# Start-up rework: conditioning vector spread through PSUM by the tensor engine, first-norm sums moved to the vector engine, modulation columns and loads reordered

A Trainium2 kernel in raw Bass, reviewed for correctness before it was run.

## The reference

~~~python
import jax, jax.numpy as jnp
from jax import lax
import numpy as np
D_MODEL = 1024
BATCH = 1
SEQ = 512
DEPTH = 2
CHUNK = 64
Q_BLOCK = 128
N_MIXERS = 3
D_FF = 2816
EPS = 1e-6
A_HEADS = 8
A_KV_HEADS = 2
A_GROUP = A_HEADS // A_KV_HEADS
A_HEAD_DIM = 128
IDX_HEADS = 8
IDX_DIM = 64
TOPK_MAX = 256
A_SIZES = (A_HEADS * A_HEAD_DIM, A_KV_HEADS * A_HEAD_DIM, A_KV_HEADS * A_HEAD_DIM, IDX_HEADS * IDX_DIM, IDX_DIM, IDX_HEADS)
B_HEADS = 8
B_HEAD_DIM = 128
B_SIZES = (B_HEADS * B_HEAD_DIM, B_HEADS * B_HEAD_DIM, B_HEADS * B_HEAD_DIM, B_HEADS, B_HEADS * B_HEAD_DIM)
C_HEADS = 4
C_KEY_DIM = D_MODEL // 2
C_VAL_DIM = D_MODEL
C_HK = C_KEY_DIM // C_HEADS
C_HV = C_VAL_DIM // C_HEADS
C_GATE_RANK = 16
C_GATE_TAU = 16.0
C_SIZES = (C_KEY_DIM, C_KEY_DIM, C_VAL_DIM, C_VAL_DIM, C_GATE_RANK)
N_A = len(range(0, DEPTH, N_MIXERS))
N_B = len(range(1, DEPTH, N_MIXERS))
N_C = len(range(2, DEPTH, N_MIXERS))
kernel_name = "hybrid_dsa_fox_gla_macaron_adaln"
def split_cols(a, sizes):
    return jnp.split(a, list(np.cumsum(sizes[:-1])), axis=-1)
def rms_norm(x, gain=None):
    xf = x.astype(jnp.float32)
    y = xf * lax.rsqrt(jnp.mean(xf * xf, axis=-1, keepdims=True) + EPS)
    if gain is not None:
        y = y * gain.astype(jnp.float32)
    return y.astype(x.dtype)
def modulate(h, shift, scale):
    return h * (1 + scale[:, None, :]) + shift[:, None, :]
def swiglu(h, w_gu, w_down):
    g, u = jnp.split(h @ w_gu, 2, axis=-1)
    return (jax.nn.silu(g) * u) @ w_down
def to_blocks(a, nb):
    return jnp.moveaxis(a.reshape(a.shape[0], nb, Q_BLOCK, *a.shape[2:]), 1, 0)
def from_blocks(o):
    o = jnp.moveaxis(o, 0, 1)
    return o.reshape(o.shape[0], o.shape[1] * o.shape[2], *o.shape[3:])
def dsa_mixer(h, w_in, q_gain, k_gain, w_out):
    B, S, _ = h.shape
    q, k, v, iq, ik, iw = split_cols(h @ w_in, A_SIZES)
    q = rms_norm(q.reshape(B, S, A_KV_HEADS, A_GROUP, A_HEAD_DIM), q_gain)
    k = rms_norm(k.reshape(B, S, A_KV_HEADS, A_HEAD_DIM), k_gain)
    v = v.reshape(B, S, A_KV_HEADS, A_HEAD_DIM)
    iq = iq.reshape(B, S, IDX_HEADS, IDX_DIM)
    iw = iw * (IDX_HEADS ** -0.5 * IDX_DIM ** -0.5)
    topk = min(TOPK_MAX, S // 4)
    nb = S // Q_BLOCK
    key_pos = jnp.arange(S)
    scale = A_HEAD_DIM ** -0.5
    def block(args):
        qb, iqb, iwb, blk = args
        q_pos = blk * Q_BLOCK + jnp.arange(Q_BLOCK)
        limit = (q_pos // CHUNK + 1) * CHUNK
        admissible = key_pos[None, :] < limit[:, None]
        dots = jax.nn.relu(jnp.einsum('bqhd,bsd->bqhs', iqb, ik))
        score = jnp.einsum('bqh,bqhs->bqs', iwb, dots).astype(jnp.float32)
        score = jnp.where(admissible[None], score, -jnp.inf)
        _, idx = lax.top_k(score, topk)
        valid = idx < limit[None, :, None]
        k_sel = jax.vmap(lambda kb, ib: kb[ib])(k, idx)
        v_sel = jax.vmap(lambda vb, ib: vb[ib])(v, idx)
        logits = jnp.einsum('bqgrd,bqkgd->bqgrk', qb, k_sel).astype(jnp.float32) * scale
        logits = jnp.where(valid[:, :, None, None, :], logits, -jnp.inf)
        p = jax.nn.softmax(logits, axis=-1).astype(v.dtype)
        return jnp.einsum('bqgrk,bqkgd->bqgrd', p, v_sel)
    o = lax.map(block, (to_blocks(q, nb), to_blocks(iq, nb), to_blocks(iw, nb), jnp.arange(nb)))
    return from_blocks(o).reshape(B, S, A_HEADS * A_HEAD_DIM) @ w_out
def fox_mixer(h, w_in, f_bias, q_gain, k_gain, w_out):
    B, S, _ = h.shape
    q, k, v, fz, g = split_cols(h @ w_in, B_SIZES)
    q = rms_norm(q.reshape(B, S, B_HEADS, B_HEAD_DIM), q_gain)
    k = rms_norm(k.reshape(B, S, B_HEADS, B_HEAD_DIM), k_gain)
    v = v.reshape(B, S, B_HEADS, B_HEAD_DIM)
    log_f = jax.nn.log_sigmoid((fz + f_bias).astype(jnp.float32))
    cum = jnp.cumsum(log_f, axis=1)
    cum_keys = jnp.transpose(cum, (0, 2, 1))[:, :, None, :]
    nb = S // Q_BLOCK
    key_pos = jnp.arange(S)
    scale = B_HEAD_DIM ** -0.5
    def block(args):
        qb, cumb, blk = args
        q_pos = blk * Q_BLOCK + jnp.arange(Q_BLOCK)
        causal = key_pos[None, :] <= q_pos[:, None]
        logits = (jnp.einsum('bqhd,bshd->bhqs', qb, k).astype(jnp.float32) * scale
                  + jnp.transpose(cumb, (0, 2, 1))[..., None] - cum_keys)
        logits = jnp.where(causal[None, None], logits, -jnp.inf)
        p = jax.nn.softmax(logits, axis=-1).astype(v.dtype)
        return jnp.einsum('bhqs,bshd->bqhd', p, v)
    o = lax.map(block, (to_blocks(q, nb), to_blocks(cum, nb), jnp.arange(nb)))
    o = from_blocks(o).reshape(B, S, B_HEADS * B_HEAD_DIM)
    return (o * jax.nn.sigmoid(g)) @ w_out
def gla_mixer(h, w_in, w_gate_up, b_gate, o_gain, w_out):
    B, S, _ = h.shape
    q, k, v, r, a_low = split_cols(h @ w_in, C_SIZES)
    log_a = jax.nn.log_sigmoid((a_low @ w_gate_up + b_gate).astype(jnp.float32)) / C_GATE_TAU
    n = S // CHUNK
    def chunks(a, d):
        return jnp.transpose(a.astype(jnp.float32).reshape(B, n, CHUNK, C_HEADS, d), (1, 0, 3, 2, 4))
    qc_all = chunks(q, C_HK) * (C_HK ** -0.5)
    kc_all = chunks(k, C_HK)
    vc_all = chunks(v, C_HV)
    la_all = chunks(log_a, C_HK)
    tri = jnp.tril(jnp.ones((CHUNK, CHUNK), dtype=bool))
    def step(state, inp):
        qc, kc, vc, lac = inp
        b = jnp.cumsum(lac, axis=2)
        diff = b[:, :, :, None, :] - b[:, :, None, :, :]
        decay = jnp.exp(jnp.where(tri[None, None, :, :, None], diff, -jnp.inf))
        attn = jnp.einsum('bhid,bhjd,bhijd->bhij', qc, kc, decay)
        o = (jnp.einsum('bhij,bhjv->bhiv', attn, vc)
             + jnp.einsum('bhid,bhdv->bhiv', qc * jnp.exp(b), state))
        b_last = b[:, :, -1:, :]
        state = (jnp.exp(b_last[:, :, 0, :])[..., None] * state
                 + jnp.einsum('bhjd,bhjv->bhdv', kc * jnp.exp(b_last - b), vc))
        return state, o
    state0 = jnp.zeros((B, C_HEADS, C_HK, C_HV), jnp.float32)
    _, o = lax.scan(step, state0, (qc_all, kc_all, vc_all, la_all))
    o = jnp.transpose(o, (1, 0, 3, 2, 4)).reshape(B, S, C_HEADS, C_HV).astype(h.dtype)
    o = rms_norm(o, o_gain).reshape(B, S, C_VAL_DIM)
    return (o * jax.nn.silu(r)) @ w_out
def setup_inputs(seed: int = 0) -> dict:
    key = jax.random.key(seed)
    ks = jax.random.split(key, 24)
    nrm = lambda k, shape, s: jax.random.normal(k, shape, jnp.float32) * s
    D = D_MODEL
    return {
        "x": nrm(ks[0], (BATCH, SEQ, D), 1.0),
        "c": nrm(ks[1], (BATCH, D), 1.0),
        "mod_w": nrm(ks[2], (DEPTH, D, 9 * D), 0.5 * D ** -0.5),
        "mod_b": nrm(ks[3], (DEPTH, 9 * D), 0.02),
        "ffn1_w_gu": nrm(ks[4], (DEPTH, D, 2 * D_FF), D ** -0.5),
        "ffn1_w_down": nrm(ks[5], (DEPTH, D_FF, D), D_FF ** -0.5),
        "ffn2_w_gu": nrm(ks[6], (DEPTH, D, 2 * D_FF), D ** -0.5),
        "ffn2_w_down": nrm(ks[7], (DEPTH, D_FF, D), D_FF ** -0.5),
        "post_gain": 1.0 + nrm(ks[8], (DEPTH, D), 0.02),
        "dsa_w_in": nrm(ks[9], (N_A, D, sum(A_SIZES)), D ** -0.5),
        "dsa_q_gain": 1.0 + nrm(ks[10], (N_A, A_HEAD_DIM), 0.02),
        "dsa_k_gain": 1.0 + nrm(ks[11], (N_A, A_HEAD_DIM), 0.02),
        "dsa_w_out": nrm(ks[12], (N_A, A_HEADS * A_HEAD_DIM, D), (A_HEADS * A_HEAD_DIM) ** -0.5),
        "fox_w_in": nrm(ks[13], (N_B, D, sum(B_SIZES)), D ** -0.5),
        "fox_f_bias": jax.random.uniform(ks[14], (N_B, B_HEADS), jnp.float32, 1.0, 4.0),
        "fox_q_gain": 1.0 + nrm(ks[15], (N_B, B_HEAD_DIM), 0.02),
        "fox_k_gain": 1.0 + nrm(ks[16], (N_B, B_HEAD_DIM), 0.02),
        "fox_w_out": nrm(ks[17], (N_B, B_HEADS * B_HEAD_DIM, D), (B_HEADS * B_HEAD_DIM) ** -0.5),
        "gla_w_in": nrm(ks[18], (N_C, D, sum(C_SIZES)), D ** -0.5),
        "gla_w_gate_up": nrm(ks[19], (N_C, C_GATE_RANK, C_KEY_DIM), C_GATE_RANK ** -0.5),
        "gla_b_gate": nrm(ks[20], (N_C, C_KEY_DIM), 0.1),
        "gla_o_gain": 1.0 + nrm(ks[21], (N_C, C_HV), 0.02),
        "gla_w_out": nrm(ks[22], (N_C, C_VAL_DIM, D), C_VAL_DIM ** -0.5),
    }
def reference(x, c, mod_w, mod_b, ffn1_w_gu, ffn1_w_down, ffn2_w_gu, ffn2_w_down, post_gain,
              dsa_w_in, dsa_q_gain, dsa_k_gain, dsa_w_out,
              fox_w_in, fox_f_bias, fox_q_gain, fox_k_gain, fox_w_out,
              gla_w_in, gla_w_gate_up, gla_b_gate, gla_o_gain, gla_w_out):
    cond = jax.nn.silu(c)
    for i in range(DEPTH):
        mod = cond @ mod_w[i] + mod_b[i]
        sh1, sc1, g1, sh2, sc2, g2, sh3, sc3, g3 = jnp.split(mod, 9, axis=-1)
        h = modulate(rms_norm(x), sh1, sc1)
        x = x + 0.5 * g1[:, None, :] * swiglu(h, ffn1_w_gu[i], ffn1_w_down[i])
        h = modulate(rms_norm(x), sh2, sc2)
        kind, j = i % N_MIXERS, i // N_MIXERS
        if kind == 0:
            y = dsa_mixer(h, dsa_w_in[j], dsa_q_gain[j], dsa_k_gain[j], dsa_w_out[j])
        elif kind == 1:
            y = fox_mixer(h, fox_w_in[j], fox_f_bias[j], fox_q_gain[j], fox_k_gain[j], fox_w_out[j])
        else:
            y = gla_mixer(h, gla_w_in[j], gla_w_gate_up[j], gla_b_gate[j], gla_o_gain[j], gla_w_out[j])
        x = x + g2[:, None, :] * y
        h = modulate(rms_norm(x), sh3, sc3)
        x = x + 0.5 * g3[:, None, :] * swiglu(h, ffn2_w_gu[i], ffn2_w_down[i])
        x = rms_norm(x, post_gain[i])
    return x
_drawn_inputs = setup_inputs
def setup_inputs(seed=0):
    import zlib
    import numpy as np
    out = dict(_drawn_inputs(seed))
    spreads = {}
    factors = {'dsa_q_gain': 8.0, 'dsa_k_gain': 8.0, 'fox_q_gain': 21.596, 'fox_k_gain': 8.0}
    for name, (base, spread) in spreads.items():
        noise = np.random.default_rng([zlib.crc32(name.encode()), seed]).standard_normal(out[name].shape)
        drawn = base * np.exp(spread * noise) if base else spread * noise
        out[name] = __import__('jax').numpy.asarray(drawn.astype(out[name].dtype))
    for name, factor in factors.items():
        out[name] = (out[name] * factor).astype(out[name].dtype)
    return out
~~~

## The kernel before

This version passed the check below.

Parts that the change does not touch are left out, as marked.

~~~python
from contextlib import ExitStack
import concourse.bass as bass
from concourse import mybir
from concourse.alu_op_type import AluOpType as ALU
F32 = mybir.dt.float32
F32R = mybir.dt.float32r
BF16 = mybir.dt.bfloat16
ACT = mybir.ActivationFunctionType
P = 128
D = 1024
SEQ = 512
KT = D // P
NB = SEQ // P
D_FF = 2816
FF_TILES = D_FF // P
THIRDS = [(0, 8), (8, 8), (16, FF_TILES - 16)]
EPS = 1e-6
HEADS = 8
KV_HEADS = 2
GROUP = HEADS // KV_HEADS
HD = 128
IDX_HEADS = 8
IDX_DIM = 64
CHUNK = 64
EARLY = 6
TOPK = 128
MASKED = -1e30
OUTSIDE = -2e38
TAKEN = -3e38
RING = 4
MOD_COLS = 9 * D // P
MOD_FIRST = 2 * KT
MOD_SLOTS = 8
MOD_RING = 4
NCOL = 2 * MOD_COLS + 2 * KT + 5
GAIN_AT = 2 * MOD_COLS
HEAD_AT = GAIN_AT + 2 * KT
BOFF = [0, 128, 384, 768]
KEYS = 1280
TOFF = [0, 512, 896, 1152]
FFN_UNITS = 2 * FF_TILES + 3 * KT
DSA_UNITS = 5 + 2 * KV_HEADS + HEADS + KT
FOX_UNITS = 1 + 4 * HEADS + KT
FFN_BASE = [0, FFN_UNITS + DSA_UNITS, 2 * FFN_UNITS + DSA_UNITS, 3 * FFN_UNITS + DSA_UNITS + FOX_UNITS]
DSA_BASE = FFN_UNITS
FOX_BASE = 3 * FFN_UNITS + DSA_UNITS
UNITS = 4 * FFN_UNITS + DSA_UNITS + FOX_UNITS
def first_tile(t):
    return KT * (1 - t % 2) + t // 2
FFN_TILES = [MOD_FIRST, MOD_FIRST + 48, MOD_FIRST + 96, 2 * MOD_COLS]
def third_units(f, t):
    base = FFN_BASE[f] + sum(2 * THIRDS[u][1] + KT for u in range(t))
    return base, base + 2 * THIRDS[t][1]
def up_tiles(f, t, pair):
    if f == 3 or t == 2:
        return range(0)
# ... lines 57 to 64 left out
def build(nc, xt, cvec, columns, mod_t, w_units, out):
    ctx = ExitStack()
    with ctx:
        def sb(name, shape, dt=F32):
            return ctx.enter_context(nc.sbuf_tensor(name, shape, dt))
        def sem(name):
            return ctx.enter_context(nc.semaphore(name))
# ... lines 72 to 111 left out
        ARENA = 6400
# ... lines 113 to 127 left out
        ikd = piece(4864, SEQ)
        dsa_k = piece(5376, 2 * SEQ).rearrange("p (t n) -> p t n", t=2)
        dsa_vT = piece(1280, 2 * SEQ).rearrange("p (t n) -> p t n", t=2)
        dsa_S = [piece(KEYS * (1 + n), KEYS) for n in range(4)]
        gain_sum, gain_sq = piece(0, SEQ), piece(SEQ, 2 * SEQ).rearrange("p (t n) -> p t n", t=2)
        fox_qk = piece(0, 2 * SEQ).rearrange("p (t n) -> p t n", t=2)
        fox_vT = piece(1024, SEQ)
        fox_sig = piece(1536, 2 * SEQ).rearrange("p (t n) -> p t n", t=2)
        fox_nb = piece(2560, 2 * SEQ).rearrange("p (t n) -> p t n", t=2)
        fox_S = [piece(3584, KEYS), piece(4864, KEYS)]
        cum = piece(4864, SEQ)
        cum_hi, cum_lo = hid_hi[0:HEADS, KT - 1, :], hid_lo[0:HEADS, KT - 1, :]
        bank = [ctx.enter_context(nc.psum_tensor(f"bank{i}", [P, SEQ], F32)) for i in range(8)]
        first_sq = [sq[:, 0, :], sq[:, 1, :], ssum[:, :]]
        S_BANK, T_BANK, KV_BANK, STAT, RB, MODB, OB, VB = (4, 5), (6, 2), (2, 3), 3, 6, 5, 7, 4
        K_BANK = (2, 6)
        raw_in = [sem(f"raw_in{s}") for s in range(RING)]
        hi_ready, lo_ready, unit_done, evicted = sem("hi_ready"), sem("lo_ready"), sem("unit_done"), sem("evicted")
        x_in = [sem(f"x_in{k}") for k in range(KT)]
        c_in, cols_in, const_ready, bf_ready, cond_ready, one_added = (
            sem("c_in"), sem("cols_in"), sem("const_ready"), sem("bf_ready"), sem("cond_ready"), sem("one_added"))
        first_in = [sem(f"first_in{s}") for s in range(MOD_SLOTS)]
        ring_in = [sem(f"ring_in{s}") for s in range(MOD_RING)]
        mod_done, sq_summed, h_full = sem("mod_done"), sem("sq_summed"), sem("h_full")
        sq_ready, ssum_added, stat_done = sem("sq_ready"), sem("ssum_added"), sem("stat_done")
        var_ready, rstd_ready, root_ready, rb_ready = sem("var_ready"), sem("rstd_ready"), sem("root_ready"), sem("rb_ready")
        normed, h_rounded, h_ready = sem("normed"), sem("h_rounded"), sem("h_ready")
        act_out, hid_rounded, hid_ready = sem("act_out"), sem("hid_rounded"), sem("hid_ready")
        posted = sem("posted")
        linked = sem("linked")
        iq_rounded, ik_rounded, ik_split = sem("iq_rounded"), sem("ik_rounded"), sem("ik_split")
        ik_spread, iw_turned, dots_done, relu_ready, relu_used = (
            sem("ik_spread"), sem("iw_turned"), sem("dots_done"), sem("relu_ready"), sem("relu_used"))
        qk_sq, qk_stat, k_rb, k_ready = sem("qk_sq"), sem("qk_stat"), sem("k_rb"), sem("k_ready")
        v_turned, v_rounded, v_ready = sem("v_turned"), sem("v_rounded"), sem("v_ready")
        q_rounded, q_split, qk_normed, qk_rounded = sem("q_rounded"), sem("q_split"), sem("qk_normed"), sem("qk_rounded")
# ... lines 164 to 173 left out
        def _(sp):
            def load(s, k=KT):
                if s >= RING:
                    sp.wait_ge(lo_ready, s - RING + 1)
                sp.dma_start(wraw[:, s % RING, 0:k, :], w_units[s, :, 0:k * P].rearrange("p (k n) -> p k n", k=k)).then_inc(raw_in[s % RING], 16)
            def first_mod(t):
                if t >= MOD_SLOTS:
                    sp.wait_ge(mod_done, t - MOD_SLOTS + 1)
                sp.dma_start(tile_slot(t), mod_t[first_tile(t), :, :]).then_inc(first_in[t % MOD_SLOTS], 16)
            for k in range(KT):
                sp.dma_start(xT[:, k, :], xt[k, :, :]).then_inc(x_in[k], 16)
            first_mod(0)
            first_mod(1)
            for s in range(RING):
                load(s)
            for t in range(2, MOD_FIRST):
                first_mod(t)
            for f in range(4):
                for t, (f0, k) in enumerate(THIRDS):
                    up, down = third_units(f, t)
                    for s in range(max(up, RING), down):
                        load(s)
                    for s in range(down, down + KT):
                        load(s, k)
                if f == 0:
                    for s in range(DSA_BASE, DSA_BASE + DSA_UNITS):
                        load(s)
                if f == 2:
                    for s in range(FOX_BASE, FOX_BASE + FOX_UNITS):
                        load(s)
            for d in range(KT):
                sp.wait_ge(posted, KT + d + 1)
                sp.dma_start(out[d, :, :], xT[:, d, :]).then_inc(stored, 16)
            sp.wait_ge(stored, 16 * KT)
        @block.gpsimd
        def _(pool):
            pool.memset(ident[:, :], 0.0).then_inc(const_ready, 1)
            pool.memset(causal[:, :], 0.0).then_inc(const_ready, 1)
            pool.memset(ones[:, :], 1.0).then_inc(const_ready, 1)
            pool.memset(minus_half[:, :], -0.5).then_inc(const_ready, 1)
            pool.wait_ge(const_ready, 4)
            pool.affine_select(out=ident[:, :], in_=ident[:, :], compare_op=ALU.not_equal, fill=1.0, base=0,
                               pattern=[[-1, P]], channel_multiplier=1).then_inc(const_ready, 1)
            pool.affine_select(out=causal[:, :], in_=causal[:, :], compare_op=ALU.is_ge, fill=MASKED, base=0,
                               pattern=[[-1, P]], channel_multiplier=1).then_inc(const_ready, 1)
            def fetch(t):
                pool.wait_ge(mod_done, max(t - MOD_RING + 1, MOD_FIRST))
                pool.dma_start(tile_slot(t), mod_t[t, :, :]).then_inc(ring_in[t % MOD_RING], 16)
            def job(j, n, at=0):
# ... lines 223 to 244 left out
            job(2, 8)
            def lo(n):
                pool.wait_ge(hi_ready, n + 1)
                pool.tensor_tensor(wlo[:, n % RING, :, :], wraw[:, n % RING, :, :],
                                   whi[:, n % RING, :, :].bitcast(F32), ALU.subtract).then_inc(lo_ready, 1)
            pool.wait_ge(lo_ready, DSA_BASE + 12)
            for j in range(HEADS):
# ... lines 252 to 272 left out
        NORM_JOB = [0, 1, 5, 6, 7, 8, 17, 18]
        SUMS_BEFORE = [0, 1, 2, 3, 3, 4, 5, 6]
        POST_RB = 4
        ROOTS_BEFORE = [0, 1, 3, 4, 5, 6, 15, 16]
        LAST_UNIT = {st: down + KT + 3 for st, down in (
            (1, third_units(0, 2)[1]), (2, DSA_BASE + 17), (3, third_units(1, 2)[1]), (5, third_units(2, 2)[1]),
            (6, FOX_BASE + 33), (7, third_units(3, 2)[1]))}
        @block.scalar
        def _(act):
            def hi(s, i=0):
                if s >= UNITS:
                    return
                act.wait_ge(raw_in[s % RING], 16 * (s // RING + 1) + 16 * i)
                if s >= RING:
                    act.wait_ge(unit_done, s - RING + 1 + RING * i)
                act.activation(whi[:, s % RING, :, :], wraw[:, s % RING, :, :], ACT.Copy).then_inc(hi_ready, 1)
            def first_square(k):
                act.wait_ge(x_in[k], 16)
                if k >= 3:
                    act.wait_ge(sq_summed, k - 2)
                act.activation(first_sq[k % 3], xT[:, k, :], ACT.Square).then_inc(sq_ready, 1)
            def square(st, d):
                if d == 0:
                    act.wait_ge(stat_done, SUMS_BEFORE[st])
                    act.activation(ssum[:, :], xT[:, 0, :], ACT.Square).then_inc(sq_ready, 1)
                else:
                    if d >= 3:
                        act.wait_ge(ssum_added, 6 * (SUMS_BEFORE[st] - 1) + d - 2)
                    act.activation(sq[:, d % 2, :], xT[:, d, :], ACT.Square).then_inc(sq_ready, 1)
            def round_h(v, layer, which):
                sh = MOD_COLS * layer + 3 * KT * which
                for k in range(KT):
                    act.wait_ge(normed, KT * v + k + 1)
                    act.activation(h_hi[:, k, :], dve_tmp[:, k % 2, :], ACT.Identity, bias=modc[:, sh + k:sh + k + 1],
                                   scale=1.0).then_inc(h_rounded, 1)
            def first_h(k):
                act.wait_ge(normed, k + 1)
                if k >= 2:
                    act.wait_ge(h_ready, k - 1)
                act.activation(sq[:, k % 2, :], dve_tmp[:, k % 2, :], ACT.Identity, bias=modc[:, k:k + 1], scale=1.0)\
                    .then_inc(h_full, 1)
                act.wait_ge(h_full, k + 1)
                act.activation(h_hi[:, k, :], sq[:, k % 2, :], ACT.Copy).then_inc(h_rounded, 1)
            def ffn(f, st):
                for t, (f0, k) in enumerate(THIRDS):
                    up, down = third_units(f, t)
                    def up_body(up, i, h0):
                        for q in range(2):
                            s = up + 2 * q
                            act.wait_ge(unit_done, s + 2 + 4 * i)
                            if s >= 4:
                                act.wait_ge(evicted, s - 2 + 4 * i)
                            act.activation(act_tmp[:, q, :], bank[s % 4][:, :], ACT.Silu).then_inc(act_out, 1)
                            hi(s + 4, i)
                            hi(s + 5, i)
# ... lines 328 to 343 left out
            def gain_square(d):
                if d >= 3:
                    act.wait_ge(gsum_added, d - 2)
                dst = gain_sum if d == 0 else gain_sq[:, d % 2, :]
                act.activation(dst, xT[:, d, :], ACT.Square, scale=gains[:, d:d + 1]).then_inc(gsq_ready, 1)
            def down_stats(down, st):
                for d in range(KT):
                    act.wait_ge(evicted, down + d + 1)
                    square(st, d)
                    if st == 3:
                        gain_square(d)
                    hi(down + d + 4)
            def exps(J, S, b):
                act.wait_ge(negmax_ready, J + 1)
                slot = J % len(S)
                sb_ = S[slot][:, BOFF[b]:BOFF[b] + (b + 1) * P]
                act.activation(sb_, sb_, ACT.Exp, bias=negmax[:, slot, b:b + 1], scale=1.0,
                               accum_out=rowsum[:, slot, b:b + 1]).then_inc(exp_done, 1)
            def round_pt(J, t):
                act.wait_ge(p_turned, NB * J + t + 1)
                if J and t == 0:
                    act.wait_ge(pv_done, J)
                act.activation(pt_hi[:, TOFF[t]:TOFF[t] + (NB - t) * P],
                               bank[T_BANK[t % 2]][:, 0:(NB - t) * P], ACT.Copy).then_inc(pt_rounded, 1)
            act.dma_start(cond[:, :], cvec[0:1, :].broadcast_to([P, D])).then_inc(c_in, 16)
            act.dma_start(cols[:, :], columns[:, :]).then_inc(cols_in, 16)
            act.wait_ge(c_in, 16)
            act.activation(cond[:, :], cond[:, :], ACT.Silu).then_inc(cond_ready, 1)
            for k in range(KT):
                first_square(k)
            hi(0)
            hi(1)
            first_h(0)
            hi(2)
            hi(3)
            for k in range(1, KT):
                first_h(k)
            ffn(0, 1)
            round_h(1, 0, 1)
            U = DSA_BASE
            for n in range(4):
                act.wait_ge(unit_done, U + max(n + 1, 2))
                act.activation(hid_hi[:, n, :], bank[(U + n) % 2][:, :], ACT.Copy).then_inc(iq_rounded, 1)
                hi(U + n + 4)
            for g in range(KV_HEADS):
                act.wait_ge(unit_done, U + 6 + g)
                act.activation(sq[:, g, :], bank[(U + 5 + g) % 2][:, :], ACT.Square).then_inc(qk_sq, 1)
                hi(U + 8 + g)
            act.wait_ge(ik_spread, 32)
            for r, src in ((0, ikx), (64, ikd)):
                act.activation(ik_hi[r:r + 64, :], src[r:r + 64, :], ACT.Copy).then_inc(ik_rounded, 1)
            hi(U + 10)
            def dsa_v_unit(g, n):
                act.wait_ge(unit_done, n + 1)
                act.wait_ge(evicted, n)
                act.activation(dsa_vT[:, g, :], bank[n % 2][:, :], ACT.Copy).then_inc(evicted, 1)
                hi(n + 4)
            dsa_v_unit(0, U + 7)
# ... lines 402 to 408 left out
            for j in range(HEADS):
                if j == 2:
                    for g in range(KV_HEADS):
                        act.wait_ge(qk_normed, g + 1)
                        act.activation(qk[:, g, :], dsa_k[:, g, :], ACT.Copy).then_inc(qk_rounded, 1)
                n = U + 8 + j
                act.wait_ge(unit_done, n + 1)
                act.wait_ge(qk_stat, max(j, 1))
                act.activation(sq[:, j % 2, :], bank[n % 2][:, :], ACT.Square).then_inc(qk_sq, 1)
                if j >= 2:
                    act.wait_ge(q_split, j - 1)
                act.activation(act_tmp[:, j % 2, :], bank[n % 2][:, :], ACT.Copy, scale=head_gain(0))\
                    .then_inc(evicted, 1)
                act.wait_ge(evicted, n + 1)
                act.activation(hid_hi[:, j, :], act_tmp[:, j % 2, :], ACT.Copy).then_inc(q_rounded, 1)
                hi(n + 4)
            dsa_v_unit(1, U + 16)
            for g in range(KV_HEADS):
                act.wait_ge(v_turned, g + 1)
                act.activation(v_hi[:, g, :, :], bank[T_BANK[g]][:, :], ACT.Copy).then_inc(v_rounded, 1)
            for j in range(HEADS + 3):
                for b in range(NB):
# ... lines 431 to 434 left out
                if j >= 3:
                    act.wait_ge(pv_done, j - 2)
                    act.activation(hid_hi[:, j - 3, :], bank[OB][:, :], ACT.Copy).then_inc(hid_rounded, 1)
            down_stats(U + 17, 2)
            round_h(2, 0, 2)
# ... lines 440 to 443 left out
            U = FOX_BASE
# ... lines 445 to 449 left out
            act.wait_ge(ls_ready, 1)
            act.activation(z_small, z_small, ACT.Ln, bias=ones[0:HEADS, 0:1], scale=1.0).then_inc(ls_ready, 1)
            def fox_units(j):
                n = U + 1 + 4 * j
                for q in range(2):
                    act.wait_ge(unit_done, n + q + 1)
                    if q == 0 and j:
                        act.wait_ge(qk_stat, 9 + j)
                    act.activation(act_tmp[:, q, :], bank[(n + q) % 2][:, :], ACT.Square).then_inc(qk_sq, 1)
                    hi(n + q + 4)
                act.wait_ge(nb_done, j + 1)
                act.activation(fox_nb[:, j % 2, :], bank[OB][:, :], ACT.Copy).then_inc(nb_ready, 1)
                act.wait_ge(unit_done, n + 3)
                act.wait_ge(evicted, n + 2)
                act.activation(fox_vT, bank[n % 2][:, :], ACT.Copy).then_inc(evicted, 1)
                for q in range(2):
                    act.wait_ge(qk_normed, 3 + 2 * j + q)
                    act.activation(qk[:, q, :], fox_qk[:, q, :], ACT.Copy).then_inc(qk_rounded, 1)
                act.wait_ge(v_turned, 3 + j)
                act.activation(v_hi[:, j % 2, :, :], bank[VB][:, :], ACT.Copy).then_inc(v_rounded, 1)
                hi(n + 6)
                act.wait_ge(unit_done, n + 4)
# ... lines 472 to 475 left out
            for j in range(HEADS + 1):
                J = HEADS + j
# ... lines 478 to 485 left out
                if j:
                    act.wait_ge(gated, j)
                    act.activation(hid_hi[:, j - 1, :], dve_tmp[:, 1, :], ACT.Copy).then_inc(hid_rounded, 1)
                if j + 1 < HEADS:
                    fox_units(j + 1)
# ... lines 491 to 494 left out
        def _(dve):
            links = [0]
            def link(ins):
                links[0] += 1
                ins.then_inc(linked, 1)
                dve.wait_ge(linked, links[0])
            def lo(s, i=0):
                if s >= UNITS:
                    return
                dve.wait_ge(hi_ready, s + 1 + RING * i)
                dve.tensor_tensor(wlo[:, s % RING, :, :], wraw[:, s % RING, :, :], whi[:, s % RING, :, :].bitcast(F32),
                                  ALU.subtract).then_inc(lo_ready, 1)
            def mod_column(t):
                if t < MOD_FIRST:
                    col = first_tile(t)
                    dve.wait_ge(first_in[t % MOD_SLOTS], 16 * (t // MOD_SLOTS + 1))
                else:
                    col = t
                    dve.wait_ge(ring_in[t % MOD_RING], 16 * ((t - MOD_FIRST) // MOD_RING + 1))
                src = tile_slot(t)
                dve.tensor_tensor_reduce(out=src, in0=src, in1=cond[:, :], scale=1.0, scalar=cols[:, col:col + 1],
                                         op0=ALU.mult, op1=ALU.add, accum_out=modc[:, col:col + 1])\
                    .then_inc(mod_done, 1)
            def add_sq(st, d):
                if 1 <= d <= 6:
                    dve.wait_ge(sq_ready, KT * SUMS_BEFORE[st] + d + 1)
                    if d >= 2:
                        dve.wait_ge(ssum_added, 6 * (SUMS_BEFORE[st] - 1) + d - 1)
                    dve.tensor_tensor(ssum[:, :], ssum[:, :], sq[:, d % 2, :], ALU.add).then_inc(ssum_added, 1)
            def split_roots(j, n):
                dve.wait_ge(rstd_ready, j + 1)
                link(dve.tensor_copy(root[:, j % 2, 0, 0:n], rstd[:, j % 2, 0:n]))
                dve.tensor_tensor(root[:, j % 2, 1, 0:n], rstd[:, j % 2, 0:n], root[:, j % 2, 0, 0:n].bitcast(F32),
                                  ALU.subtract).then_inc(root_ready, 1)
            def spread_rstd(st):
                j = NORM_JOB[st]
                dve.wait_ge(stat_done, SUMS_BEFORE[st] + 1)
                dve.tensor_scalar(var[:, j % 2, 0:NB], bank[OB][:, 0:NB], 1.0 / D, EPS, ALU.mult, ALU.add)\
                    .then_inc(var_ready, 1)
# ... lines 534 to 537 left out
            def spread_both():
                j, n = NORM_JOB[3] % 2, NORM_JOB[4] % 2
                dve.wait_ge(stat_done, 4)
                link(dve.tensor_scalar(gain_sums[:, :], bank[OB][:, NB:2 * NB], 1.0 / D, None, ALU.mult))
                dve.tensor_scalar(var[:, j, 0:NB], bank[OB][:, 0:NB], 1.0 / D, EPS, ALU.mult, ALU.add)\
# ... lines 543 to 546 left out
                link(dve.tensor_tensor(gain_sums[:, :], gain_sums[:, :], rstd[:, j, 0:NB], ALU.mult))
                dve.tensor_scalar(var[:, n, 0:NB], gain_sums[:, :], EPS, None, ALU.add).then_inc(var_ready, 1)
                split_roots(NORM_JOB[3], NB)
                dve.wait_ge(rstd_ready, NORM_JOB[4] + 1)
# ... lines 551 to 553 left out
            def norm(v, st, layer, which, fused=False):
                base = MOD_COLS * layer + 3 * KT * which
                dve.wait_ge(mod_done, base + 2 * KT)
                column = modc[:, base + KT:base + 2 * KT]
                if fused:
# ... lines 559 to 577 left out
            def make_gate(layer, which):
                base = MOD_COLS * layer + 3 * KT * which + 2 * KT
                dve.wait_ge(mod_done, base + KT)
                link(dve.tensor_scalar(gate[:, :], modc[:, base:base + KT], 0.5, None, ALU.mult))
            def add_x(s, d, i, g):
                dve.wait_ge(unit_done, s + 1 + 4 * i)
                dve.scalar_tensor_tensor(out=xT[:, bass.ds(i * 4 + d, 1), :], in0=bank[s % 4][:, :].unsqueeze(1),
                                         scalar=g[:, bass.ds(i * 4 + d, 1)], in1=xT[:, bass.ds(i * 4 + d, 1), :],
                                         op0=ALU.mult, op1=ALU.add).then_inc(evicted, 1)
            def down_stats(down, st, g):
                for d in range(KT):
                    add_x(down + d, d, 0, g)
# ... lines 590 to 593 left out
                            dve.wait_ge(gsum_added, d - 2)
                        dve.tensor_tensor(gain_sum, gain_sum, gain_sq[:, (d - 1) % 2, :], ALU.add)\
                            .then_inc(gsum_added, 1)
                    if d:
                        lo(down + d + 3)
            def ffn(f, st):
                for t, (f0, k) in enumerate(THIRDS):
                    up, down = third_units(f, t)
                    tile0 = HID_BASE[("ffn", f)] + f0
                    pair0 = PAIR_BASE[f] + f0
                    for n in range(k):
                        s, q = up + 2 * n, n % 2
                        for m in up_tiles(f, t, n):
                            mod_column(m)
                        dve.wait_ge(act_out, pair0 + n + 1)
                        dve.tensor_tensor(dve_tmp[:, q, :], act_tmp[:, q, :], bank[(s + 1) % 4][:, :], ALU.mult)\
                            .then_inc(evicted, 2)
                        lo(s + 4)
                        dve.wait_ge(hid_rounded, tile0 + n + 1)
                        dve.tensor_tensor(hid_lo[:, n, :], dve_tmp[:, q, :], hid_hi[:, n, :].bitcast(F32),
                                          ALU.subtract).then_inc(hid_ready, 1)
                        lo(s + 5)
                    if t == 0:
                        make_gate(f // 2, 2 * (f % 2))
                    if t < 2:
                        for d in range(KT):
                            for m in down_tiles(f, t, d):
                                mod_column(m)
                            add_x(down + d, d, 0, gate)
                            lo(down + d + 4)
                    else:
                        down_stats(down, st, gate)
            def post(st, layer):
                spread_rstd(st)
                for d in range(KT):
                    at = KT * layer + d
                    dve.scalar_tensor_tensor(out=xT[:, d, :], in0=xT[:, d, :], scalar=gains[:, at:at + 1],
                                             in1=bank[RB][:, :], op0=ALU.mult, op1=ALU.mult).then_inc(posted, 1)
            def mask_rows(J, S, b, bias, scale):
                dve.wait_ge(s_done, NB * J + b + 1)
                if J >= len(S) and b == 0:
                    dve.wait_ge(p_turned, NB * (J - len(S) + 1))
# ... lines 636 to 652 left out
            def split_pt(J, t):
                dve.wait_ge(pt_rounded, NB * J + t + 1)
                at, w = TOFF[t], (NB - t) * P
                dve.tensor_tensor(pt_lo[:, at:at + w], bank[T_BANK[t % 2]][:, 0:w], pt_hi[:, at:at + w].bitcast(F32),
                                  ALU.subtract).then_inc(pt_ready, 1)
            def split_v(slot, src, n):
                dve.wait_ge(v_rounded, n)
                dve.tensor_tensor(v_lo[:, slot, :, :], src[:, :].rearrange("p (b n) -> p b n", b=NB),
                                  v_hi[:, slot, :, :].bitcast(F32), ALU.subtract).then_inc(v_ready, 1)
            dve.wait_ge(const_ready, 6)
            dve.tensor_copy(ident_r[:, :], ident[:, :])
            dve.tensor_copy(ident_b[:, :], ident[:, :]).then_inc(bf_ready, 1)
            dve.wait_ge(cols_in, 16)
            groups = cols[:, 0:2 * MOD_COLS].rearrange("p (g n) -> p g n", g=6)[:, :, KT:2 * KT]
            dve.tensor_scalar(groups, groups, 1.0, None, ALU.add).then_inc(one_added, 1)
            dve.tensor_scalar(kgain[:, 0:1], head_gain(1), float(HD) ** 0.5, None, ALU.mult)
            dve.tensor_scalar(kgain[:, 1:2], head_gain(3), float(HD) ** 0.5, None, ALU.mult).then_inc(one_added, 1)
            dve.wait_ge(one_added, 2)
            dve.wait_ge(cond_ready, 1)
            mod_column(0)
            mod_column(1)
            spread_rstd(0)
            def first_norm(k):
                dve.wait_ge(mod_done, 2 * k + 2)
                if k >= 2:
                    dve.wait_ge(h_full, k - 1)
                dve.scalar_tensor_tensor(out=dve_tmp[:, k % 2, :], in0=xT[:, k, :], scalar=modc[:, KT + k:KT + k + 1],
                                         in1=bank[RB][:, :], op0=ALU.mult, op1=ALU.mult).then_inc(normed, 1)
            first_norm(0)
            lo(0)
            lo(1)
            for k in range(1, KT):
                mod_column(2 * k)
                mod_column(2 * k + 1)
                first_norm(k)
            ffn(0, 1)
            norm(1, 1, 0, 1)
            U = DSA_BASE
            for n in range(4):
                dve.wait_ge(iq_rounded, n + 1)
                dve.tensor_tensor(hid_lo[:, n, :], bank[(U + n) % 2][:, :], hid_hi[:, n, :].bitcast(F32), ALU.subtract)\
                    .then_inc(evicted, 1)
                lo(U + 4 + n)
            dve.wait_ge(unit_done, U + 5)
            dve.tensor_copy(ikx[0:72, :], bank[(U + 4) % 2][0:72, :]).then_inc(evicted, 1)
            for g in range(KV_HEADS):
                dve.wait_ge(qk_sq, g + 1)
                dve.tensor_scalar(dsa_k[:, g, :], bank[(U + 5 + g) % 2][:, :], kgain[:, 0:1], None, ALU.mult)\
# ... lines 701 to 752 left out
            dve.tensor_scalar(var[:, 1, 0:NB * EARLY], bank[STAT][:, 0:NB * EARLY], 1.0, HD * EPS, ALU.mult,
                              ALU.add).then_inc(var_ready, 1)
            top_k(3, 10, 16)
            dve.wait_ge(qk_stat, 1 + HEADS)
            dve.tensor_scalar(var[:, 0, NB * EARLY:], bank[STAT][:, NB * EARLY:NB * HEADS], 1.0, HD * EPS, ALU.mult,
                              ALU.add).then_inc(var_ready, 1)
            dve.wait_ge(rstd_ready, 4)
            for j in range(HEADS + 3):
# ... lines 761 to 783 left out
                if j >= 3:
                    dve.wait_ge(hid_rounded, HID_BASE["dsa"] + j - 2)
                    dve.tensor_tensor(hid_lo[:, j - 3, :], bank[OB][:, :], hid_hi[:, j - 3, :].bitcast(F32),
                                      ALU.subtract).then_inc(hid_ready, 1)
            dve.wait_ge(mod_done, 6 * KT)
            down_stats(U + 17, 2, modc[:, 5 * KT:6 * KT])
            norm(2, 2, 0, 2)
# ... lines 791 to 798 left out
            U = FOX_BASE
            z, z_small = dve_tmp[0:HEADS, 0, :], dve_tmp[0:HEADS, 1, :]
            dve.wait_ge(unit_done, U + 1)
            dve.memset(sq[0:HEADS, 0, :], 1.0)
            dve.tensor_scalar(z, bank[U % 2][0:HEADS, :], f_bias[:, 0:1], None, ALU.add).then_inc(evicted, 1)
            dve.wait_ge(evicted, U + 1)
            dve.scalar_tensor_tensor(out=z_small, in0=z, scalar=-1.0, in1=z, op0=ALU.mult, op1=ALU.min)\
# ... lines 806 to 837 left out
            for j in range(HEADS + 1):
                J = HEADS + j
# ... lines 840 to 864 left out
                if j + 1 < HEADS:
                    fox_units(j + 1)
            dve.wait_ge(mod_done, MOD_COLS + 6 * KT)
            down_stats(U + 33, 6, modc[:, MOD_COLS + 5 * KT:MOD_COLS + 6 * KT])
            norm(5, 6, 1, 2)
# ... lines 870 to 872 left out
        def _(pe):
# ... lines 874 to 882 left out
            def unit(s, i, dst, K, A_hi, A_lo, free, ready=None):
                pe.wait_ge(lo_ready, s + 1 + RING * i)
                if free > 0 or not isinstance(i, int):
                    pe.wait_ge(evicted, free + RING * i)
                for k in range(K):
                    if ready is not None:
# ... lines 889 to 894 left out
            def pair(s, i, banks, free, v=None):
                pe.wait_ge(lo_ready, s + 2 + RING * i)
                if s > 2 or not isinstance(i, int):
                    pe.wait_ge(evicted, free + RING * i)
                for k in range(KT):
                    if v is not None:
# ... lines 901 to 915 left out
            def stat(st):
# ... lines 917 to 930 left out
                keep_warm(2, st)
                pe.wait_ge(sq_ready, KT * (SUMS_BEFORE[st] + 1))
                for b in range(NB):
                    ins = pe.matmul(bank[OB][:, b:b + 1], sq[:, 1, b * P:(b + 1) * P], ones[:, 0:1], start=False,
                                    stop=True, skip_group_check=True)
                ins.then_inc(stat_done, 1)
                keep_warm(8, st)
                pe.wait_ge(root_ready, ROOTS_BEFORE[st] + 1)
                spread(bank[POST_RB if st == 3 else RB], NORM_JOB[st], 0).then_inc(rb_ready, 1)
                if st == 3:
                    keep_warm(8)
# ... lines 942 to 982 left out
                for t in range(NB):
                    cols_ = slice(TOFF[t], TOFF[t] + (NB - t) * P)
                    for n, (V, PT) in enumerate(((v_hi, pt_hi), (v_hi, pt_lo), (v_lo, pt_hi))):
                        ins = pe.matmul(bank[OB][:, t * P:SEQ], V[:, v, t, :], PT[:, cols_], start=(t == n == 0),
                                        stop=(t == NB - 1 and n == 2))
                ins.then_inc(pv_done, 1)
            def score(dst, q_hi, q_lo, k_hi, k_lo, last):
                pe.matmul(dst, q_hi, k_hi, start=True, stop=False)
                pe.matmul(dst, q_hi, k_lo, start=False, stop=False)
                return pe.matmul(dst, q_lo, k_hi, start=False, stop=last)
            def first_stat():
                pe.wait_ge(const_ready, 6)
                for k in range(KT):
                    pe.wait_ge(sq_ready, k + 1)
                    for b in range(NB):
                        ins = pe.matmul(bank[OB][:, b:b + 1], first_sq[k % 3][:, b * P:(b + 1) * P], ones[:, 0:1],
                                        start=(k == 0 and b == 0), stop=(k == KT - 1), skip_group_check=True)
                    ins.then_inc(sq_summed if k < KT - 1 else stat_done, 1)
                pe.wait_ge(root_ready, 1)
                spread(bank[RB], 0, 0).then_inc(rb_ready, 1)
            def first_units():
                def part(q0, k):
                    pe.wait_ge(lo_ready, q0 + 2)
                    pe.wait_ge(h_rounded, k + 1)
                    for q in (q0, q0 + 1):
                        with_hi(bank[q][:, :], q, k, h_hi[:, k, :], k == 0)
                    pe.wait_ge(h_ready, k + 1)
                    for q in (q0, q0 + 1):
                        ins = with_lo(bank[q][:, :], q, k, h_lo[:, k, :], k == KT - 1)
                    return ins
# ... lines 1013 to 1022 left out
            U = DSA_BASE
# ... lines 1024 to 1075 left out
            def dsa_score(j, b):
# ... lines 1077 to 1081 left out
                score(bank[S_BANK[b % 2]][:, 0:w], hid_hi[:, j, b * P:w], hid_lo[:, j, b * P:w], qk[:, g, 0:w],
                      qk[:, 2 + g, 0:w], True).then_inc(s_done, 1)
            def heads(j, lag, score_of, turn_of, pv_of):
                order = [(0, 0), (0, 1), (1, 0), (0, 2), (1, 1), (0, 3), (1, 2), (1, 3), (2, 0)]
# ... lines 1086 to 1108 left out
            U = FOX_BASE
            pair(U, 0, (U % 2, (U + 1) % 2), U, 4)
            def fox_units(j):
# ... lines 1112 to 1120 left out
                pe.matmul(bank[OB][:, :], head, cum_hi, start=True, stop=False)
                pe.matmul(bank[OB][:, :], head, cum_lo, start=False, stop=True).then_inc(nb_done, 1)
                pe.wait_ge(qk_sq, 12 + 2 * j)
                for q in range(2):
# ... lines 1125 to 1150 left out
            for j in range(HEADS + 1):
                J = HEADS + j
# ... lines 1153 to 1170 left out
HID_BASE = {("ffn", 0): 0, "dsa": 22, ("ffn", 1): 30, ("ffn", 2): 52, "fox": 74, ("ffn", 3): 82}
PAIR_BASE = [0, 22, 44, 66]
# ... lines 1173 to 1206 left out
def kernel(**inputs):
# ... lines 1208 to 1216 left out
    for name in ("xt", "cvec", "columns", "mod_t", "w_units"):
        a = _np.ascontiguousarray(laid[name])
        arrays[f"in_{name}_dram"] = a
        args.append(nc.dram_tensor(f"in_{name}_dram", a.shape, _mybir.dt.from_np(a.dtype), kind="ExternalInput").ap())
    args.append(nc.dram_tensor("out_0_dram", (KT, P, SEQ), _mybir.dt.float32, kind="ExternalOutput").ap())
# ... lines 1222 to 1225 left out
~~~

## The change

The change shortens the start of the kernel. Only one row of the conditioning vector is loaded and passed through Silu. The tensor engine then spreads it over 128 partitions into a two-bank PSUM tensor, which the first sixteen modulation columns read directly while ScalarE keeps an SBUF copy for the later ones. The first norm's squares are summed on VectorE so that four matmuls finish the statistic, and modulation columns and weight loads are reordered so that work on the critical path comes first.

~~~diff
--- before.py
+++ after.py
@@ -136,20 +136,25 @@
         fox_nb = piece(2560, 2 * SEQ).rearrange("p (t n) -> p t n", t=2)
         fox_S = [piece(3584, KEYS), piece(4864, KEYS)]
         cum = piece(4864, SEQ)
         cum_hi, cum_lo = hid_hi[0:HEADS, KT - 1, :], hid_lo[0:HEADS, KT - 1, :]
-        bank = [ctx.enter_context(nc.psum_tensor(f"bank{i}", [P, SEQ], F32)) for i in range(8)]
-        first_sq = [sq[:, 0, :], sq[:, 1, :], ssum[:, :]]
+        low = [ctx.enter_context(nc.psum_tensor(f"bank{i}", [P, SEQ], F32)) for i in range(4)]
+        middle = ctx.enter_context(nc.psum_tensor("bank45", [P, 2, SEQ], F32))
+        high = [ctx.enter_context(nc.psum_tensor(f"bank{i}", [P, SEQ], F32)) for i in (6, 7)]
+        bank = [b[:, :] for b in low] + [middle[:, n, :] for n in range(2)] + [b[:, :] for b in high]
+        cond_wide = middle.rearrange("p a n -> p (a n)")
         S_BANK, T_BANK, KV_BANK, STAT, RB, MODB, OB, VB = (4, 5), (6, 2), (2, 3), 3, 6, 5, 7, 4
         K_BANK = (2, 6)
         raw_in = [sem(f"raw_in{s}") for s in range(RING)]
         hi_ready, lo_ready, unit_done, evicted = sem("hi_ready"), sem("lo_ready"), sem("unit_done"), sem("evicted")
         x_in = [sem(f"x_in{k}") for k in range(KT)]
-        c_in, cols_in, const_ready, bf_ready, cond_ready, one_added = (
-            sem("c_in"), sem("cols_in"), sem("const_ready"), sem("bf_ready"), sem("cond_ready"), sem("one_added"))
+        c_in, cols_in, const_ready, bf_ready, one_added = (
+            sem("c_in"), sem("cols_in"), sem("const_ready"), sem("bf_ready"), sem("one_added"))
+        silu_ready, cond_spread, cond_kept, first_added = (
+            sem("silu_ready"), sem("cond_spread"), sem("cond_kept"), sem("first_added"))
         first_in = [sem(f"first_in{s}") for s in range(MOD_SLOTS)]
         ring_in = [sem(f"ring_in{s}") for s in range(MOD_RING)]
-        mod_done, sq_summed, h_full = sem("mod_done"), sem("sq_summed"), sem("h_full")
+        mod_done, h_full = sem("mod_done"), sem("h_full")
         sq_ready, ssum_added, stat_done = sem("sq_ready"), sem("ssum_added"), sem("stat_done")
         var_ready, rstd_ready, root_ready, rb_ready = sem("var_ready"), sem("rstd_ready"), sem("root_ready"), sem("rb_ready")
         normed, h_rounded, h_ready = sem("normed"), sem("h_rounded"), sem("h_ready")
         act_out, hid_rounded, hid_ready = sem("act_out"), sem("hid_rounded"), sem("hid_ready")
@@ -183,11 +188,15 @@
             for k in range(KT):
                 sp.dma_start(xT[:, k, :], xt[k, :, :]).then_inc(x_in[k], 16)
             first_mod(0)
             first_mod(1)
-            for s in range(RING):
-                load(s)
-            for t in range(2, MOD_FIRST):
+            load(0)
+            load(1)
+            first_mod(2)
+            first_mod(3)
+            load(2)
+            load(3)
+            for t in range(4, MOD_FIRST):
                 first_mod(t)
             for f in range(4):
                 for t, (f0, k) in enumerate(THIRDS):
                     up, down = third_units(f, t)
@@ -288,10 +297,10 @@
                 act.activation(whi[:, s % RING, :, :], wraw[:, s % RING, :, :], ACT.Copy).then_inc(hi_ready, 1)
             def first_square(k):
                 act.wait_ge(x_in[k], 16)
                 if k >= 3:
-                    act.wait_ge(sq_summed, k - 2)
-                act.activation(first_sq[k % 3], xT[:, k, :], ACT.Square).then_inc(sq_ready, 1)
+                    act.wait_ge(first_added, k - 2)
+                act.activation(ssum[:, :] if k == 0 else sq[:, k % 2, :], xT[:, k, :], ACT.Square).then_inc(sq_ready, 1)
             def square(st, d):
                 if d == 0:
                     act.wait_ge(stat_done, SUMS_BEFORE[st])
                     act.activation(ssum[:, :], xT[:, 0, :], ACT.Square).then_inc(sq_ready, 1)
@@ -364,12 +373,12 @@
                 if J and t == 0:
                     act.wait_ge(pv_done, J)
                 act.activation(pt_hi[:, TOFF[t]:TOFF[t] + (NB - t) * P],
                                bank[T_BANK[t % 2]][:, 0:(NB - t) * P], ACT.Copy).then_inc(pt_rounded, 1)
-            act.dma_start(cond[:, :], cvec[0:1, :].broadcast_to([P, D])).then_inc(c_in, 16)
+            act.dma_start(cond[0:1, :], cvec[0:1, :]).then_inc(c_in, 16)
             act.dma_start(cols[:, :], columns[:, :]).then_inc(cols_in, 16)
             act.wait_ge(c_in, 16)
-            act.activation(cond[:, :], cond[:, :], ACT.Silu).then_inc(cond_ready, 1)
+            act.activation(cond[0:1, :], cond[0:1, :], ACT.Silu).then_inc(silu_ready, 1)
             for k in range(KT):
                 first_square(k)
             hi(0)
             hi(1)
@@ -377,8 +386,10 @@
             hi(2)
             hi(3)
             for k in range(1, KT):
                 first_h(k)
+                if k == 1:
+                    act.activation(cond[:, :], cond_wide, ACT.Copy).then_inc(cond_kept, 1)
             ffn(0, 1)
             round_h(1, 0, 1)
             U = DSA_BASE
             for n in range(4):
@@ -511,9 +522,10 @@
                 else:
                     col = t
                     dve.wait_ge(ring_in[t % MOD_RING], 16 * ((t - MOD_FIRST) // MOD_RING + 1))
                 src = tile_slot(t)
-                dve.tensor_tensor_reduce(out=src, in0=src, in1=cond[:, :], scale=1.0, scalar=cols[:, col:col + 1],
+                dve.tensor_tensor_reduce(out=src, in0=src, in1=cond_wide if t < MOD_FIRST else cond[:, :],
+                                         scale=1.0, scalar=cols[:, col:col + 1],
                                          op0=ALU.mult, op1=ALU.add, accum_out=modc[:, col:col + 1])\
                     .then_inc(mod_done, 1)
             def add_sq(st, d):
                 if 1 <= d <= 6:
@@ -602,26 +614,26 @@
                     tile0 = HID_BASE[("ffn", f)] + f0
                     pair0 = PAIR_BASE[f] + f0
                     for n in range(k):
                         s, q = up + 2 * n, n % 2
-                        for m in up_tiles(f, t, n):
-                            mod_column(m)
                         dve.wait_ge(act_out, pair0 + n + 1)
                         dve.tensor_tensor(dve_tmp[:, q, :], act_tmp[:, q, :], bank[(s + 1) % 4][:, :], ALU.mult)\
                             .then_inc(evicted, 2)
                         lo(s + 4)
+                        lo(s + 5)
                         dve.wait_ge(hid_rounded, tile0 + n + 1)
                         dve.tensor_tensor(hid_lo[:, n, :], dve_tmp[:, q, :], hid_hi[:, n, :].bitcast(F32),
                                           ALU.subtract).then_inc(hid_ready, 1)
-                        lo(s + 5)
+                        for m in up_tiles(f, t, n):
+                            mod_column(m)
                     if t == 0:
                         make_gate(f // 2, 2 * (f % 2))
                     if t < 2:
                         for d in range(KT):
+                            add_x(down + d, d, 0, gate)
+                            lo(down + d + 4)
                             for m in down_tiles(f, t, d):
                                 mod_column(m)
-                            add_x(down + d, d, 0, gate)
-                            lo(down + d + 4)
                     else:
                         down_stats(down, st, gate)
             def post(st, layer):
                 spread_rstd(st)
@@ -667,9 +679,14 @@
             dve.tensor_scalar(groups, groups, 1.0, None, ALU.add).then_inc(one_added, 1)
             dve.tensor_scalar(kgain[:, 0:1], head_gain(1), float(HD) ** 0.5, None, ALU.mult)
             dve.tensor_scalar(kgain[:, 1:2], head_gain(3), float(HD) ** 0.5, None, ALU.mult).then_inc(one_added, 1)
             dve.wait_ge(one_added, 2)
-            dve.wait_ge(cond_ready, 1)
+            for k in range(1, KT):
+                dve.wait_ge(sq_ready, k + 1)
+                if k >= 2:
+                    dve.wait_ge(first_added, k - 1)
+                dve.tensor_tensor(ssum[:, :], ssum[:, :], sq[:, k % 2, :], ALU.add).then_inc(first_added, 1)
+            dve.wait_ge(cond_spread, 1)
             mod_column(0)
             mod_column(1)
             spread_rstd(0)
             def first_norm(k):
@@ -684,8 +701,9 @@
             for k in range(1, KT):
                 mod_column(2 * k)
                 mod_column(2 * k + 1)
                 first_norm(k)
+            dve.wait_ge(cond_kept, 1)
             ffn(0, 1)
             norm(1, 1, 0, 1)
             U = DSA_BASE
             for n in range(4):
@@ -991,14 +1009,17 @@
                 pe.matmul(dst, q_hi, k_lo, start=False, stop=False)
                 return pe.matmul(dst, q_lo, k_hi, start=False, stop=last)
             def first_stat():
                 pe.wait_ge(const_ready, 6)
-                for k in range(KT):
-                    pe.wait_ge(sq_ready, k + 1)
-                    for b in range(NB):
-                        ins = pe.matmul(bank[OB][:, b:b + 1], first_sq[k % 3][:, b * P:(b + 1) * P], ones[:, 0:1],
-                                        start=(k == 0 and b == 0), stop=(k == KT - 1), skip_group_check=True)
-                    ins.then_inc(sq_summed if k < KT - 1 else stat_done, 1)
+                pe.wait_ge(silu_ready, 1)
+                for n in range(2):
+                    ins = pe.matmul(bank[4 + n], ones[0:1, :], cond[0:1, n * SEQ:(n + 1) * SEQ], start=True, stop=True)
+                ins.then_inc(cond_spread, 1)
+                pe.wait_ge(first_added, KT - 1)
+                for b in range(NB):
+                    ins = pe.matmul(bank[OB][:, b:b + 1], ssum[:, b * P:(b + 1) * P], ones[:, 0:1], start=(b == 0),
+                                    stop=True, skip_group_check=True)
+                ins.then_inc(stat_done, 1)
                 pe.wait_ge(root_ready, 1)
                 spread(bank[RB], 0, 0).then_inc(rb_ready, 1)
             def first_units():
                 def part(q0, k):
~~~

## The check

The check is the build for the chip, then a run in the instruction-level simulator with its race detector on. The run must end, and the outputs must be finite and agree with the reference within bounds. The ways it can end:

A. it passes
B. a data race: two accesses to the same memory (SBUF, PSUM or DRAM) that nothing orders, a PSUM bank conflict among them
C. a semaphore race: a wait that different increments can meet, or an increment or clear that is not ordered with a wait and can change what the wait sees
D. deadlock or hang: instructions wait on each other for ever, whether the build finds the cycle, the simulator stops, or the run times out
E. NaN or inf turns up in an output or on the way
F. wrong values: finite, but they differ from the reference by more than the check allows
G. a read of memory that was never written or still holds another tile's data, or an access out of bounds
H. the build refuses the kernel: no space, an operand or instruction that the hardware rules do not allow, or a check of the builder such as low-precision accumulation
I. the chip stops the program with an error

## The review, before the run

**`cond_wide` (banks 4 and 5): least trusted.** Three engines touch it.
- PE writes it after `pe.wait_ge(silu_ready, 1)`, and the second matmul raises `cond_spread`.
- DVE waits for `cond_spread` and reads all 1024 columns in `mod_column(0)` to `mod_column(15)`.
- ACT reads the same 1024 columns in `act.activation(cond[:, :], cond_wide, ACT.Copy)`, right after `first_h(1)`.

The write is ordered before ACT's read. `first_h(1)` waits for `normed` 2, and DVE reaches that only after `cond_spread`.

Nothing orders ACT's read against DVE's later reads. After `first_norm(1)`, DVE goes on to `mod_column(4)`, which waits only for its tile's DMA. `first_norm(2)` needs `h_full` 1, which is already met. `first_norm(3)` needs `h_full` 2, which ACT raises before the copy. DVE's wait on `cond_kept` comes only after all sixteen columns.

The copy can therefore run beside columns 4, 5 and later. Each side streams 1024 fp32 per partition, about 1 µs, so the window is wide. `hi(2)` and `hi(3)` also hold ACT back until loads 2 and 3 have landed, which pushes the copy towards the arrival of tile 4.

No byte is overwritten, so the values would be right. The Trainium skill's PSUM page, however, counts ScalarE and VectorE reading one bank and quadrant together as a collision, reads against reads included. In the visible old code, whenever ACT and DVE both read a bank, a semaphore puts one after the other (`iq_rounded`, `qk_sq`, `pt_rounded`, `v_rounded`). This is the first visible pair without one. The open point is whether the race detector counts two reads.

**`cond` in SBUF.** PE reads row 0 before `cond_spread`. ACT overwrites it after `normed` 2, so that is ordered. Columns 16 and up read `cond` after `cond_kept`. Safe.

**First squares.** ACT writes `ssum` for k=0 and `sq[:, k % 2, :]` otherwise. For k=3 it waits for `first_added` 1, the add that read slot 1; for k=7 it waits for 5. DVE's adds wait for `sq_ready` k+1 and for the previous add. The total is 7, which matches PE's `first_added, KT - 1`. `sq_ready` still ends at 8, so later statistics keep their counts. `first_h` reuses `sq` only after the chain through `stat_done` and `normed`. Safe.

**Statistic matmuls.** `start=(b == 0)` clears the bank's bits, and columns 1 to 3 then overwrite. That gives one sum per token. Safe.

**Bank layout.** Four single banks, one of 4 KiB and two more make 16 KiB. Each matmul stays inside one bank. The elements of `bank` are now access patterns, and slicing patterns is already done with the arena pieces. A two-bank read by DVE or ACT is allowed, and each DVE instruction has only one PSUM tensor input.

**Spread matmul.** K=1, M=128, N=512. It needs `ones` to be 128 columns wide. The declaration is not shown, but `ones[:, 0:1]` elsewhere implies more than one column. A product with 1.0 should preserve the value at the check's precision.

**Reordered `mod_column`.** All `up_tiles` columns of the first third still come before `make_gate`. The wait inside Pool's `fetch` is only on `mod_done`, and no cycle appears. `lo(s + 5)` needs `hi(s + 5)`, which ACT issues straight after the Silu. `lo_ready` order is unchanged.

**SP order.** Loads 0 to 3 have no wait, and tiles 4 to 7 have none either. Tiles 8 and up wait for `mod_done`, which earlier tiles supply. No deadlock.

**Later use of banks 4 and 5.** The scores and `POST_RB` come after FFN 0, whose `hid_ready` follows `cond_kept`. Safe in the code shown.

Chances: A 34%, B 54%, C 2%, D 2%, E 1%, F 2%, G 1%, H 3%, I 1%.

Forecast: B

## The result

The version failed with a data race.

~~~text
PsumBankConflict: PSUM bank conflict (core 0): Activation READ(bank45) and the earlier DVE READ(bank45) both use PSUM bank 4, partitions 0-31, and nothing orders them: the earlier instruction is DVE instruction #30 and engine Activation is only synchronized with DVE instructions through #27. Two engines may not access one 2048-byte PSUM bank within the same 32-partition quadrant at the same time, reads included and whether or not their bytes overlap (here partitions 0-127 on DVE and 0-127 on Activation): the bank is one single-ported RAM per partition and the hardware does not arbitrate. On trn2 the NEFF runs to completion and NRT reports TRAINIUM_NC_ERROR_TYPE_PSUM_COLLISION (NRT_EXEC_COMPLETED_WITH_ERR, code 1004), a colliding read can return corrupted data and a colliding Activation or DVE write is mostly dropped; measured for every pairing of a PE write, an Activation read or write and a DVE read or write in one block, clean across quadrants and across banks. Order the two with a semaphore wait, or put them on different banks. (neuron-cc's scheduler fences such pairs, in a pass concourse does not run; Tile serializes the accesses to each PSUM bank.)
Prior Instruction I-3453 : DVE TENSOR_TENSOR_REDUCE wait:S[first_in5]>=16 out=[dt.float32@arena_set+5120:[[6400, 128], [1, 1024]], dt.float32@modc_set+2:[[144, 128], [1, 1]]] in=[dt.float32@arena_set+5120:[[6400, 128], [1, 1024]], dt.float32@bank45_set:[[1024, 128], [1, 1024]], dt.float32@cols_set+2:[[165, 128], [1, 1]], 1] isa_opcode=174 verify=True op_name=TENSOR_TENSOR_REDUCE rd1_en=True subdim=0 shape=CustomDveShape.TTSS imm2=0.0 row=1 perf_max=0 stateful=False 
Current Instruction I-1182 : ACT Activation out=[dt.float32@cond_set:[[1024, 128], [1, 1024]]] in=[dt.float32@bank45_set:[[1024, 128], [1, 1024]], 0, 1, 0] func=ActivationFunctionType.Copy  update:S[cond_kept]++1
~~~

## The repair

A later version passed the same check. Against the failing version:

~~~diff
--- before.py
+++ after.py
@@ -381,20 +381,20 @@
             for k in range(KT):
                 first_square(k)
             hi(0)
             hi(1)
             first_h(0)
             hi(2)
             hi(3)
             for k in range(1, KT):
                 first_h(k)
-                if k == 1:
-                    act.activation(cond[:, :], cond_wide, ACT.Copy).then_inc(cond_kept, 1)
+            act.wait_ge(mod_done, MOD_FIRST)
+            act.activation(cond[:, :], cond_wide, ACT.Copy).then_inc(cond_kept, 1)
             ffn(0, 1)
             round_h(1, 0, 1)
             U = DSA_BASE
             for n in range(4):
                 act.wait_ge(unit_done, U + max(n + 1, 2))
                 act.activation(hid_hi[:, n, :], bank[(U + n) % 2][:, :], ACT.Copy).then_inc(iq_rounded, 1)
                 hi(U + n + 4)
             for g in range(KV_HEADS):
                 act.wait_ge(unit_done, U + 6 + g)
~~~

## Why

**Fault.** The copy on ScalarE and the modulation columns on VectorE both read the PSUM tensor `middle`, banks 4 and 5. No semaphore separates the copy from columns 4 to 9. The ScalarE lines are:

`if k == 1:`
`act.activation(cond[:, :], cond_wide, ACT.Copy).then_inc(cond_kept, 1)`

The VectorE reads come from `in1=cond_wide if t < MOD_FIRST else cond[:, :]`, in `mod_column(0)` to `mod_column(15)`.

**Which pair the tool names.** The VectorE instruction waits on `first_in5` at 16, updates arena offset 5120 and writes `modc` column 2. For t = 5, `first_tile` gives 8·(1 − 1) + 2 = 2, and its semaphore is `first_in[5]`. So it is `mod_column(5)`, issued in trip k = 2 of the VectorE loop, just before `first_norm(2)`.

**Why nothing orders them.**
1. The last VectorE event ScalarE waits for before the copy is in `first_h(1)`: `act.wait_ge(normed, k + 1)`, that is `normed` at 2. `first_norm(1)` raises it.
2. VectorE then goes straight on to `mod_column(4)` and `mod_column(5)`. Each waits only for its own tile.
3. The copy does not wait for these columns. They do not wait for the copy either, because `dve.wait_ge(cond_kept, 1)` comes after the whole loop.

This fits the message that Activation is synchronized with VectorE only up to an earlier instruction. By the same argument `mod_column(4)` and columns 6 to 9 carry no ordering either. Columns 10 to 15 do, through `h_full`. `first_norm(4)` needs `h_full` 3 from `first_h(2)`, which follows the copy in ScalarE's order.

**Repair.** The copy moves behind the whole `first_h` loop and gains `act.wait_ge(mod_done, MOD_FIRST)`. `mod_done` reaches 16 when `mod_column(15)` completes, so every VectorE read of `cond_wide` is finished before the copy starts. VectorE still waits for `cond_kept` before `ffn(0, 1)`, where the columns read `cond` instead. The two engines now use the banks in turn. That removes the conflict and does not merely silence the check.

**How the two parts share the work (neither was run alone).**
- The move looks sufficient. The last `first_h` waits for `normed` 8, raised by `first_norm(7)`, which itself waits for `mod_done` at 2·7 + 2 = 16. The new wait then states that order explicitly.
- The wait alone, at the old position, would hang. ScalarE would stand at the copy wanting `mod_done` 16. VectorE, after `mod_column(9)`, would stand in `first_norm(4)` wanting `h_full` 3, which comes from `first_h(2)` after the copy. `mod_done` would stay at 10.

At the new position there is no such cycle, since columns 0 to 15 need nothing from the copy. The repair contains no unrelated lines.

**Not settled.** The message's instruction numbers #27 and #30 cannot be matched line by line, because some VectorE lines are left out. Whether the two reads overlapped in time, and for how long, is not shown.

## On a chip

It could do harm when the two reads use one bank at the same time. The Trainium skill's PSUM page reports that a ScalarE read beside a VectorE read in one bank and quadrant raised the collision error (status 1004) on 20 of 20 executes, with colliding readers mostly getting wrong data. Here that could corrupt the kept `cond` or a modulation column; this kernel was not run on a chip.

## The review in hindsight

The review chose B and named the failing pair. The deciding step was tracing what ScalarE last waited for before the copy and what VectorE could do next: "After `first_norm(1)`, DVE goes on to `mod_column(4)`, which waits only for its tile's DMA", together with the observation that `cond_kept` is awaited only after all sixteen columns. The tool reported column 5, inside the range the review gave.

There are two flaws. The smaller is that "Nothing orders ACT's read against DVE's later reads" goes too far: `first_norm(4)` waits for `h_full` 3, which ScalarE raises after the copy, so columns 10 to 15 are ordered after it. The larger is that "No byte is overwritten, so the values would be right" holds only for a memory that tolerates simultaneous reads. The same PSUM page the review cited says colliding reads mostly return wrong data, so on the chip the values are at risk too.

The review also left open "whether the race detector counts two reads" and gave a pass 34%. The page counts reads against reads as a collision, and the check's class B includes bank conflicts, so the doubt could have been smaller.

## What to carry to other kernels

When operands move from SBUF to PSUM, check every pair of engines that touch the bank, reads against reads included, because the bank and quadrant decide and not the bytes. For each pair, find the last semaphore one engine waited on and list what the other may issue after it. When a wait is added to separate them, check that the engine now waiting does not hold back a signal the other needs first; here the copy was placed after all the `first_h` calls, among them those whose signals VectorE needs to reach its last column.
